# A change to a kernel

A Trainium2 kernel in raw Bass. Each change is traced through the code before it is run; then its result is given, and at the end why.

## The inputs

From the reference program:

~~~python
D_MODEL = 1024
BATCH = 1
SEQ = 256
DEPTH = 1
EPS = 1e-6
NEG = -1e30
A_HEADS = 8
A_KV_HEADS = 2
A_HEAD_DIM = 64
WINDOW = 128
BLOCK = 128
N_BUCKETS = 32
MAX_DISTANCE = 128
B_HEADS = 8
Q_LORA = 384
KV_LORA = 256
NOPE_DIM = 64
ROPE_DIM = 32
V_DIM = 64
ROPE_THETA = 10000.0
A_WIDTH = A_HEADS * A_HEAD_DIM
B_WIDTH = B_HEADS * V_DIM
MIX_WIDTH = A_WIDTH + B_WIDTH
IN_SPLITS = (A_WIDTH, A_KV_HEADS * A_HEAD_DIM, A_KV_HEADS * A_HEAD_DIM, Q_LORA, KV_LORA, ROPE_DIM)
IN_WIDTH = sum(IN_SPLITS)
N_EXPERTS = 16
EXPERT_FF = 1024
CAPACITY_FACTOR = 2
DEPTH_2 = 2
N_MIXERS = 2
S5_GROUP = 16
S5_GROUPS = D_MODEL // S5_GROUP
S5_STATE = 64
S5_CHUNK = 128
DT_MIN = 1e-3
DT_MAX = 1e-1
FOX_HEADS = 16
FOX_HEAD_DIM = D_MODEL // FOX_HEADS
Q_BLOCK = 128
FGATE_B_LO = 2.0
FGATE_B_HI = 6.0
D_FF = 2816
CONV_W = 3
N_S5 = (DEPTH_2 + 1) // 2
N_FOX = DEPTH_2 // 2
_drawn_inputs = setup_inputs
def setup_inputs(seed=0):
    out = dict(first_inputs(seed))
    for name, value in second_inputs(seed + 1).items():
        if name != "x":
            out[name + "_2"] = value
    return out
def setup_inputs(seed=0):
    import zlib
    import numpy as np
    out = dict(_drawn_inputs(seed))
    spreads = {}
    factors = {'a_sink': 8.0,
     'norm_g_2': 8.0,
     'ada_b_2': 5.599,
     's5_lam_re_2': 64.0,
     's5_lam_im_2': 64.0,
     's5_log_dt_2': 64.0,
     's5_b_re_2': 64.0,
     's5_b_im_2': 64.0,
     's5_c_re_2': 64.0,
     's5_c_im_2': 64.0,
     'ffn_conv_b_2': 8.0,
     'final_g_2': 32.78}
    for name, (base, spread) in spreads.items():
        noise = np.random.default_rng([zlib.crc32(name.encode()), seed]).standard_normal(out[name].shape)
        drawn = base * np.exp(spread * noise) if base else spread * noise
        out[name] = __import__('jax').numpy.asarray(drawn.astype(out[name].dtype))
    for name, factor in factors.items():
        out[name] = (out[name] * factor).astype(out[name].dtype)
    return out
~~~

## The kernel

This version passes the check below. Parts that the changes do not touch are left out, as marked.

~~~python
from contextlib import ExitStack
import concourse.bass as bass
import numpy as np
from concourse import mybir
F32 = mybir.dt.float32
I32 = mybir.dt.int32
F32R = mybir.dt.float32r
ALU = mybir.AluOpType
ACT = mybir.ActivationFunctionType
AX = mybir.AxisListType
ds = bass.ds
P = 128
D = 1024
T = 256
NT = T // P
NC = D // P
# ... lines 17 to 34 left out
Z_COLS = [(0, 512), (512, 512), (1024, Z_W - 1024)]
LINE = 2 * T - 1
NE = 16
CAP = 2 * T // NE
S5G, S5C, S5P = 64, 16, 64
PAIRS = S5G // 2
SL = 4
TJ = T // SL
FH, FD = 16, 64
DFF = 2816
NF = DFF // P
LAYERS = 4
SLOTS = 6
SLOT = 4096
STEPS = 6
# ... lines 50 to 52 left out
    at = 0
# ... lines 54 to 60 left out
ROWS = {"qr": (0, 32), "kr": (32, 32), "sink": (64, 8), "all": (0, 72)}
CONST = {"ident": (0, 128), "ones": (128, 128), "mask": (256, 256), "sel4": (512, 32), "sel1": (544, 1),
# ... lines 63 to 98 left out
def weight_plan():
    order, slot_of, nth, before, high_slot = [], {}, {}, {}, {}
    uses, holds, at = [0] * SLOTS, [None] * SLOTS, 0
    def load(name, n=1, times=1, to=None, first=None, high=None):
        nonlocal at
        at = at if to is None else to
        first = sum(k[0] == name for k in order) if first is None else first
        for i in range(first, first + n):
            order.append((name, i))
            slot_of[name, i], nth[name, i], before[name, i] = at, uses[at], [holds[at]]
            holds[at] = (name, i)
            uses[at] += times
            at = (at + 1) % SLOTS
            if high is not None:
                high_slot[name, i] = high
                before[name, i].append(holds[high])
                holds[high] = (name, i)
# ... lines 116 to 126 left out
    load("ada", 1, to=0)
    load("ada", 1, to=2)
# ... lines 129 to 167 stand in the diff
        return "z_mm", 2 * (i + 1)
    if name == "ada":
# ... lines 170 to 176 left out
    if name == "s5":
        return ("s5out_mm", i - 1) if i >= 4 else (("u_mm", "glu_mm")[i // 2], 2 * (i % 2 + 1))
# ... lines 179 to 186 stand in the diff
          s5_in, s5_glu, s5_out, braw, craw, fox_in, fox_out, up0, dn0, up1, dn1, final_g, out):
    order, slot_of, nth_of, before, high_slot = weight_plan()
    line_dram = nc.dram_tensor("bias_line", [AH, BANK], F32).ap()
    sums_dram = nc.dram_tensor("forget_sums", [FH, T], F32).ap()
    with ExitStack() as ctx:
        def sb(name, shape, dt=F32):
            return ctx.enter_context(nc.sbuf_tensor(name, shape, dt))
        sems = {}
        def S(name):
            if name not in sems:
                sems[name] = ctx.enter_context(nc.semaphore(name))
            return sems[name]
        ps = ctx.enter_context(nc.psum_tensor("ps", [P, 8, BANK], F32))
        with nc.sbuf_tensor("ring", [P, SLOTS, SLOT], F32) as ring:
# ... lines 201 to 203 left out
        with nc.sbuf_tensor("XH", [P, 2 * NT * D], F32) as XH:
# ... lines 205 to 209 left out
        kc = sb("kc", [P, CONST["all"][1]])
        pc = sb("pc", [P, COLS["all"][1]])
        pr = sb("pr", [P, ROWS["all"][1]])
        rb = sb("rb", [BUCKETS + 1, AH])
        wr = sb("wr", [P, NC, NE])
        wf = sb("wf", [P, NC, FH])
        zb = sb("zb", [1, BANK], mybir.dt.bfloat16)
        modraw = sb("modraw", [P, LAYERS, 24])
        mod = sb("mod", [P, LAYERS, 24])
        gsc = sb("gsc", [P, LAYERS, NC])
        silz = sb("silz", [P, NC, STEPS + 31])
# ... lines 221 to 224 left out
        adaS = sb("adaS", [P, 2, BANK])
        WN = 21520
        with nc.sbuf_tensor("W", [P, WN], F32) as W:
# ... lines 228 to 239 left out
        def C(name, i=0):
            a, n = COLS[name]
            assert i < n
            return pc[:, a + i:a + i + 1]
# ... lines 244 to 249 left out
        ident = K("ident")
# ... lines 251 to 256 left out
        kTa = kTa_[:, 0:T]
# ... lines 258 to 289 left out
        (O_, Bt_, E_, Kc_, Gs, Us, Ys, xe_, Gw_, ScT, aT_, sT, Ck_, Bx_, Bc_, ta_, tb_, PW_, NP_, OW_) = carve(
            PAIRS * 2 * SL * S5C, NC * 2 * SL * S5P, PAIRS * 2 * TJ, NC * SL * S5C, D, D, D, NC * CAP, NT * P, T,
            NC * CAP, NC * CAP, PAIRS * 2 * S5C, 2 * SL * P, 2 * SL * 4 * S5C, 320, 320, 2 * 5 * PAIRS, 5 * PAIRS,
            4 * 2 * 5 * S5C)
# ... lines 294 to 302 left out
        Ck = Ck_.rearrange("p (r k c) -> p r k c", r=PAIRS, k=2)
# ... lines 304 to 326 left out
        at = 12800
# ... lines 328 to 348 left out
        to = Bt_[:, 0:1024].rearrange("p (s k q j) -> p s k q j", s=2, k=2, q=4)
# ... lines 350 to 355 left out
        at = 2 * NC * T
        uh, ul = (split_part(at + i * 4096, 4096, "p (b a n) -> p b a n", b=2, a=2) for i in range(2))
        at += 2 * 4096
        dh, dl = (split_part(at + i * 2 * D, 2 * D, "p (b n) -> p b n", b=2) for i in range(2))
# ... lines 360 to 365 left out
        fg = kc[:, CONST["mask"][0]:CONST["mask"][0] + D]
# ... lines 367 to 377 left out
        (_, fqT_, fkT_, fv_, nf_, ft_, PT2_, Rf_) = carve(NC * T, NC * T, NC * T, NT * D, FH * 384, 4 * T, 2 * BANK,
                                                          BANK)
# ... lines 380 to 388 left out
        ft = ft_.rearrange("p (k t) -> p k t", k=4)
# ... lines 390 to 395 stand in the diff
            act.wait_ge(filled_sem[slot_of[name]], filled_at(*name))
            for half in halves:
                a = slice(half * SLOT // 2, (half + 1) * SLOT // 2)
                act.activation(ringr[:, high_slot[name], a], ring[:, slot_of[name], a], ACT.Copy
                               ).then_inc(S("w_high"), 1)
# ... lines 401 to 407 left out
        filled_sem = [S(f"slot{i}_filled") for i in range(SLOTS)]
        N_PARAMS = 4
        IDENT = CONST["ident"][1]
# ... lines 411 to 447 left out
        block = ctx.enter_context(nc.Block())
        @block.sync
        def _(sp):
            for t in range(NT):
                sp.dma_start(X[:, t, :], x[0, t * P:(t + 1) * P, :]).then_inc(S(f"x{t}_loaded"), 16)
            def begin(name, i):
                for past in before[name, i]:
                    if past:
                        sem, value = released(*past)
                        sp.wait_ge(S(sem), value)
                return slot_of[name, i]
            def load(s, n, src):
                sp.dma_start(ring[:, s, 0:n], src).then_inc(filled_sem[s], 16)
            expert_src = (w_gate, w_up, w_down)
            def block(w, i):
                return w[ds(i, 1)].rearrange("a p n -> p (a n)")
            def expert(e, j):
# ... lines 465 to 500 stand in the diff
                            for j in range(2):
                                sp.wait_ge(S("expert_mm"), e * SLOTS + (j + 1))
                                expert(e + 1, j)
                        for j in range(2, SLOTS):
                            sp.wait_ge(S("expert_mm"), (NE - 2) * SLOTS + j + 1)
# ... lines 506 to 519 stand in the diff
            for t in range(NT):
                sp.wait_ge(S("final"), t + 1)
                sp.dma_start(out[0, t * P:(t + 1) * P, :], XN[:, t, :]).then_inc(S("out_written"), 16)
            sp.wait_ge(S("out_written"), 16 * NT)
        @block.tensor
        def _(pe):
            def filled(name, i, more=0):
                s = slot_of[name, i]
                pe.wait_ge(filled_sem[s], filled_at(name, i, more))
                return ring[:, s, :]
            def mm(o, l, r, a, z_, **kw):
                return pe.matmul(o, l, r, start=a, stop=z_, skip_group_check=True, **kw)
# ... lines 532 to 539 left out
            def ht_ready(k):
                pe.wait_ge(S("ht_act"), k + 3)
                pe.wait_ge(S("ht_dve"), k + 3)
            def first_ready(k):
                pe.wait_ge(S("ht_act"), 2 * k + 3)
# ... lines 545 to 567 stand in the diff
                for half in range(2):
                    pe.wait_ge(S(f"w_low{half}"), APART.index((name, i)) + 1)
# ... lines 570 to 595 left out
            def gate_rows(layer, banks):
                for c in range(NC):
# ... lines 598 to 603 stand in the diff
            for c in range(NC):
                for t in range(NT):
                    last = pe.transpose(ps[:, c // 2, (c % 2) * T + t * P:(c % 2) * T + t * P + P],
# ... lines 607 to 617 stand in the diff
                    pe.wait_ge(S("line_loaded"), 32)
# ... lines 619 to 638 left out
            for t in range(NT):
                for i in range(4):
                    last = pe.transpose(ps[:, t, i * P:i * P + P], z[:, t, i * P:i * P + P], ident)
# ... lines 642 to 648 stand in the diff
# ... lines 649 to 740 left out
            def attention(first, last_, beside):
                scores(first)
                scores(first + 1)
                for s in range(first, last_):
# ... lines 745 to 752 left out
# ... lines 753 to 760 stand in the diff
            ada_product(1)
# ... lines 762 to 812 left out
            for s in range(4, 8):
# ... lines 814 to 821 left out
                else:
                    wo_group(4)
                    wo_group(5)
                    pe.wait_ge(S("sq_summed"), 2)
# ... lines 826 to 833 stand in the diff
# ... lines 834 to 852 left out
            pe.wait_ge(S("ht_dve"), 2)
# ... lines 854 to 857 left out
# ... lines 858 to 876 stand in the diff
                    last = mm(ps[:, bank, 0:(e1 - e0) * CAP], rows_, GallR[:, t, e0 * CAP:e1 * CAP],
# ... lines 878 to 887 left out
# ... lines 888 to 904 stand in the diff
# ... lines 905 to 910 left out
                    last.then_inc(S("expert_mm"), 1)
# ... lines 912 to 918 left out
# ... lines 919 to 927 stand in the diff
                        last = mm(ps[:, 4, s_ * T + f * CAP:s_ * T + f * CAP + CAP], src[:, f * P:f * P + P],
# ... lines 929 to 963 left out
            for b in range(2):
                expert(0, b)
# ... lines 966 to 980 stand in the diff
# ... lines 981 to 996 left out
            def far(ct):
                pe.wait_ge(S("st_ready"), 2 * ct + 2)
                pe.wait_ge(S("rot_out"), ct + 1)
                for n in range(SL):
                    for k in range(2):
                        for q in range(4):
                            last = mm(ps[32 * q:32 * q + 32, 4 + ct % 2, n * TJ:n * TJ + TJ],
                                      Cst[:, ct % 2, q, k * SL + n, :], xst[:, ct % 2, q, k, 0:TJ], False, k == 1,
                                      tile_position=(0, 32 * q))
                last.then_inc(S("cy_mm"), 1)
            def glu(i, half):
# ... lines 1008 to 1031 stand in the diff
            glu(1, 1)
# ... lines 1033 to 1051 left out
            def ffn(k, turned):
# ... lines 1053 to 1096 left out
                up(NF // 2 - 1, 1)
# ... lines 1098 to 1112 stand in the diff
                wh, wl = (ringr[:, s, :].rearrange("p (c n) -> p c n", c=NC)
                          for s in (high_slot["fox", 4 + n], slot_of["fox", 4 + n]))
                for c in range(c0, c1):
                    if t == 0 and c % 4 == 0:
                        pe.wait_ge(S(f"w_low{c // 4}"), APART.index(("fox", 4 + n)) + 1)
# ... lines 1118 to 1162 left out
        def _(act):
# ... lines 1164 to 1175 stand in the diff
# ... lines 1176 to 1201 left out
            def features_high(k, t, high):
                r = slice(t * P, t * P + P)
                act.wait_ge(S("ht_wide"), 2 * (k - 1) + t + 1)
                act.activation(high[:, 4:8, r], HT[:, 4:8, r], ACT.Copy).then_inc(S("ht_high"), 1)
            def both_halves(k, r, layer, high):
# ... lines 1207 to 1209 left out
                for t in range(NT):
# ... lines 1211 to 1223 stand in the diff
                act.wait_ge(S("max_ready"), s + 1)
                scale = float(BQ) ** -0.5 if 2 <= u < 4 else 1.0
# ... lines 1226 to 1251 left out
                act.wait_ge(filled_sem[raw], filled_at("w_in", n))
# ... lines 1253 to 1307 left out
            qa_copied(0)
# ... lines 1309 to 1316 stand in the diff
                act.activation(cT[:, j, :], ps[:, (5, 2, 3)[j // 2], (j % 2) * T:(j % 2) * T + T], ACT.Copy,
                               scale=C("cq", j) if j < 3 else C("ckv", j - 3)).then_inc(S("c_copied"), 1)
# ... lines 1319 to 1400 left out
            for c in range(NC):
# ... lines 1402 to 1410 stand in the diff
                act.wait_ge(S("expert_mm"), at(6, 2))
                act.activation(Gs.rearrange("p (b n) -> p b n", b=2), ps[:, 0:2, :],
# ... lines 1413 to 1418 stand in the diff
                    for c in range(NC):
                        act.wait_ge(S("xe_mm"), 8 + c + 1)
                        act.activation(xeA[:, c, 2 * CAP:], ps[:, 5 + c % 2, 0:(NE - 2) * CAP], ACT.Copy,
                                       scale=C("ln2", c)).then_inc(S("xe_copied"), 1)
                if b:
                    act.wait_ge(S("table_mm"), i + 1)
                    act.activation(Bt_[:, i * BANK:i * BANK + BANK] if isinstance(i, int) else Bt_[:, ds(i * BANK, BANK)],
                                   ps[:, 7, :], ACT.Copy).then_inc(S("bt_copied"), 1)
                act.wait_ge(S("expert_mm"), at(6, 6))
                act.activation(Ys[:, 0:BANK], ps[:, 5, :], ACT.Copy).then_inc(S("y0_copied"), 1)
# ... lines 1429 to 1462 left out
            for j in range(4):
                act.wait_ge(S("u_mm"), j + 1)
                for c in range(2):
# ... lines 1466 to 1484 stand in the diff
# ... lines 1485 to 1497 left out
                               ACT.Sigmoid).then_inc(S("glu_sig"), 1)
# ... lines 1499 to 1516 stand in the diff
                row_squares(turned, 0, None, "x_gated", 8 * k + 2)
# ... lines 1518 to 1553 left out
            row_squares(3, 0, None, "x_gated", 6)
# ... lines 1555 to 1561 stand in the diff
                               ACT.Copy, scale=float(FD) ** -0.5).then_inc(S("fq_copied"), 1)
# ... lines 1563 to 1592 left out
            for s in range(8, 16):
# ... lines 1594 to 1602 left out
                if s in (11, 12):
                    apart_high(act, 13, (s - 11,))
# ... lines 1605 to 1611 stand in the diff
# ... lines 1612 to 1615 left out
        def _(pool):
# ... lines 1617 to 1657 left out
# ... lines 1658 to 1664 stand in the diff
# ... lines 1665 to 1685 left out
# ... lines 1686 to 1691 stand in the diff
# ... lines 1692 to 1694 left out
            pool.wait_ge(S("expert_mm"), 2)
# ... lines 1696 to 1739 left out
        def _(v):
# ... lines 1741 to 1810 left out
            def win_low(n, half):
                raw, high, m = slot_of["w_in", n], high_slot["w_in", n], NC // 2 * Z_COLS[n][1]
                a = slice(half * m, half * m + m)
                v.wait_ge(S("row_w_high"), 2 * n - 1 + half)
                tt(ringr[:, raw, a], ring[:, raw, a], ringr[:, high, a].bitcast(F32), ALU.subtract
# ... lines 1816 to 1823 stand in the diff
# ... lines 1824 to 1845 left out
            for t in range(NT):
# ... lines 1847 to 1852 stand in the diff
# ... lines 1853 to 2123 left out
            def modulation(kept, a, b):
                v.wait_ge(S("ada_kept"), kept)
                own(tt(mod[:, a:b, :], modraw[:, a:b, :],
                       CC("adab").rearrange("p (l n) -> p l n", l=LAYERS)[:, a:b], ALU.add))
                own(ts(gsc[:, a:b, :], mod[:, a:b, 8:16], 1.0, None, ALU.add))
                tt(gsc[:, a:b, :], gsc[:, a:b, :], CC("norm").rearrange("p (l n) -> p l n", l=LAYERS)[:, a:b],
                   ALU.mult).then_inc(S("mod_ready"), 1)
# ... lines 2131 to 2150 left out
            t0 = ckt_.rearrange("p (r c) -> p r c", c=S5C)
            own(tt(Ck[:, :, 0, :], cr_[:, 0], kr_, ALU.mult))
            own(tt(t0, cr_[:, 1], ki_, ALU.mult))
# ... lines 2154 to 2161 stand in the diff
                for t in range(NT):
                    last = ts(Gw[:, t, :], K("slot"), posT[:, t, ds(i * 2 + b, 1)], aff[:, t, ds(i * 2 + b, 1)],
                              ALU.is_equal, ALU.mult)
                last.then_inc(S("gw_ready"), 1)
                v.wait_ge(S("expert_mm"), at(6, 4))
                v.tensor_copy(Us.rearrange("p (b n) -> p b n", b=2), ps[:, 2:4, :]).then_inc(S("u_copied"), 1)
                v.wait_ge(S("silu_done"), at(1, 1))
                tt(aT_, sT, ps[:, 4, T:2 * T], ALU.mult).then_inc(S("act_ready"), 1)
                if b:
                    v.wait_ge(S("table_mm"), i + 1)
                    kc_ = Kc_[:, ds(i * (SL * S5C), SL * S5C)]
                    stt(kc_[:, 0:S5C], K("mask16"), pc[:, ds(i + COLS["s5d"][0], 1)], ps[:, 0, 0:S5C], ALU.mult,
                        ALU.add)
                    v.tensor_copy(kc_[:, S5C:SL * S5C], ps[:, 0, S5C:SL * S5C]).then_inc(S("kc_copied"), 1)
                v.wait_ge(S("expert_mm"), at(6, 6))
                v.tensor_copy(Ys[:, BANK:D], ps[:, 6, :]).then_inc(S("y1_copied"), 1)
                v.wait_ge(S("x_added"), at(4, 4))
                for j, k in enumerate((0, 2, 1, 3)):
                    v.wait_ge(S("scatter_mm"), at(4, j + 1))
                    xs_part = X[:, k % 2, BANK * (k // 2):BANK * (k // 2) + BANK]
                    tt(xs_part, xs_part, ps[:, k, :], ALU.add).then_inc(S("x_added"), 1)
# ... lines 2183 to 2239 left out
            apart_low(v, 3, 0)
# ... lines 2241 to 2247 stand in the diff
                v.wait_ge(S("glu_sig"), j + 1)
# ... lines 2249 to 2255 left out
            v.wait_ge(S("gate_copied"), 1)
# ... lines 2257 to 2267 stand in the diff
                up_low(0, 0)
# ... lines 2269 to 2342 left out
            for j in range(FH // 2):
                pair = nf[:, 2 * j:2 * j + 2, :]
                own(tt(pair[:, :, T:T + P], pair[:, :, 0:P], K("mask")[:, P:T].unsqueeze(1).to_broadcast([P, 2, P]),
                       ALU.add))
# ... lines 2347 to 2352 stand in the diff
                v.wait_ge(S("row_high"), 2 + u - 3)
# ... lines 2354 to 2365 left out
            ffn(1, 4, 3, 5, fox_added, lambda: None)
# ... lines 2367 to 2373 stand in the diff
def kernel(**inputs):
# ... lines 2375 to 2406 left out
        "ak": column(np.tile(a["a_k_norm_g"], (1, 2))),
# ... lines 2408 to 2412 left out
    braw = np.stack([a[n][0].reshape(PAIRS, P, S5C).transpose(1, 0, 2) for n in ("s5_b_re_2", "s5_b_im_2")], 1)
# ... lines 2414 to 2421 left out
        "wrt": tiles(a["w_router"][0]), "wff": tiles(a["fox_w_in_2"][0][:, 3 * D:]),
# ... lines 2423 to 2442 left out
~~~

## The check

Each version is built for the chip and then run in the instruction-level simulator with its race detector on. The run must end, and the outputs must be finite and agree with the reference within bounds. A version can fail by a data race, a semaphore race, a deadlock, NaN or inf, wrong values, a read of memory that it has not written, or a refusal by the build. The simulator fills memory that was never written with NaN and refuses most reads of bytes that still belong to an earlier tile.

## Change 1, to the kernel above

~~~diff
--- before.py
+++ after.py
@@ -129,39 +129,34 @@
     load("w_o", 2, to=4)
     load("ada", 1, to=1)
     load("ada", 1, to=3)
-    load("ada", 1, to=2)
-    load("ada", 1, to=0)
+    load("expert", 1, NE - 1, to=2, first=0)
     load("ada", 1, to=1)
+    load("expert", 1, NE - 1, to=0, first=1)
     load("ada", 1, to=3)
-    load("ada", 1, to=2)
-    load("ada", 1, to=0)
     for i, slot in ((2, 4), (3, 5), (4, 1), (5, 3)):
         load("expert", 1, NE, to=slot, first=i)
-    load("expert", 1, NE - 1, to=2, first=0)
-    load("expert", 1, NE - 1, to=0, first=1)
     load("s5", 1, to=2, high=0)
     load("ada", 2, to=4)
     load("s5", 1, to=1, high=3)
     load("ada", 2, to=4)
     load("s5", 1, to=2, high=0)
-    for slot in (1, 3, 1):
-        load("ada", 1, to=slot)
+    load("ada", 2, to=4)
+    load("s5", 1, to=1, high=3)
+    for _ in range(3):
+        load("ada", 2, to=4)
     load("s5", 1, to=4, high=5)
-    for slot in (3, 1, 3, 1, 3):
-        load("ada", 1, to=slot)
-    load("s5", 1, to=1, high=3)
     load("s5", 1, to=2, high=0)
-    load("up0", 1, NF // 2, to=4)
-    load("down0", 1, NF // 2, to=5)
-    load("up0", 1, NF // 2, to=1)
-    load("down0", 1, NF // 2, to=3)
-    for i in range(8):
+    load("up0", 1, 0, to=1)
+    load("down0", 1, 0, to=3)
+    load("ada", 2, to=4)
+    load("fox", 1, to=2, high=0)
+    load("ada", 1, to=1)
+    load("ada", 1, to=3)
+    for i in range(1, 8):
         raw, high = ((2, 0), (4, 5), (1, 3))[i % 3]
         load("fox", 1, to=raw, high=high)
-    load("up1", 1, NF // 2, to=1)
-    load("up1", 1, NF // 2, to=3)
-    load("down1", 1, NF // 2, to=2)
-    load("down1", 1, NF // 2, to=0)
+    load("up1", 1, 0, to=1)
+    load("down1", 1, 0, to=3)
     return order, slot_of, nth, before, high_slot
 def released(name, i):
     if name == "w_in":
@@ -179,8 +174,9 @@
     if name == "fox":
         return ("fox_mm", (2, 4, 6, 8, 11, 12)[i]) if i < 6 else ("foxout_mm", i - 3)
     k = int(name[-1])
-    return name[:-1] + "_mm", NF * k + NF - 1 + i
-ADA_FIRST = 12
+    return name[:-1] + "_low", NF * (k + 1)
+SESSIONS = [(0, 0, 6), (1, 0, 2), (1, 2, 6), (2, 0, 6), (3, 0, 2), (3, 2, 6)]
+SESSION_OF = [k for k, (_, a, b) in enumerate(SESSIONS) for _ in range(a, b)]
 TURN_BANKS = {1: ((0, 2), (1, 3)), 2: ((2, 3), (0, 1)), 3: ((2, 3), (0, 1)), 4: ((4, 5), (0, 1))}
 ROOTED = {2: 2, 3: 3, 4: 5, 5: 6, 6: 8}
 def build(nc, x, cons, cols, rows, relb, wrt, wff, bf16z, w_in, w_qb, w_kvb, w_o, w_gate, w_up, w_down, ada_w,
@@ -390,6 +386,11 @@
         PT2 = PT2_.rearrange("p (b n) -> p b n", b=2)
         def filled_at(name, i, more=0):
             return more * 16 + 16 * (nth_of[name, i] + 1)
+        def ffn_raw(name, k, b):
+            n = 2048 if name == "up" else 1024
+            return ring[:, slot_of[f"{name}{k}", 0], b * n:b * n + n]
+        def ffn_filled(eng, name, k, b, i):
+            eng.wait_ge(S(f"{name}{b}_filled"), i * 16 + 16 * (NF // 2 * k + 1))
         APART = [("s5", i) for i in range(6)] + [("fox", i) for i in range(8)]
         def apart_high(act, n, halves=(0, 1)):
             name = APART[n]
@@ -465,36 +466,51 @@
                 load(slot_of["expert", j], SLOT, block(expert_src[j // 2], e * 2 + j % 2))
             def ffn_tiles(k, i, first):
                 for b in range(2):
-                    for name, n, src, parts in ((f"up{k}", 2048, (up0, up1)[k], ("up_low",)),
-                                                (f"down{k}", 1024, (dn0, dn1)[k], ("down_low",))):
-                        if first:
-                            s = begin(name, b)
-                        else:
-                            s = slot_of[name, b]
-                            for part in parts:
-                                sp.wait_ge(S(part), i * 2 + (NF * k + b - 1))
-                        load(s, n, src[ds(i * 2 + b, 1)].rearrange("a p n -> p (a n)"))
+                    for name, n, src in (("up", 2048, (up0, up1)[k]), ("down", 1024, (dn0, dn1)[k])):
+                        if not first:
+                            sp.wait_ge(S(f"{name}_low"), i * 2 + (NF * k + b - 1))
+                        elif b == 0:
+                            begin(f"{name}{k}", 0)
+                        sp.dma_start(ffn_raw(name, k, b), src[ds(i * 2 + b, 1)].rearrange("a p n -> p (a n)")
+                                     ).then_inc(S(f"{name}{b}_filled"), 16)
             for name, i in order:
                 if name == "w_in":
                     a, n = Z_COLS[i]
                     s = begin(name, i)
-                    load(s, NC * n, w_in[:, NC * a:NC * a + NC * n])
+                    if i == 0:
+                        h = NC // 2 * n
+                        sp.dma_start(ring[:, s, 0:h], w_in[:, 0:h]).then_inc(S("w_in_half"), 16)
+                        sp.dma_start(ring[:, s, h:2 * h], w_in[:, h:2 * h]).then_inc(filled_sem[s], 16)
+                        sp.dma_start(rb[:, :], relb).then_inc(S("line_loaded"), 16)
+                        sp.dma_start(kc[:, IDENT:], cons[:, IDENT:]).then_inc(S("line_loaded"), 16)
+                    else:
+                        load(s, NC * n, w_in[:, NC * a:NC * a + NC * n])
+                    if i == 2:
+                        sp.dma_start(pr[:, :], rows.partition_broadcast(P)).then_inc(S("params"), 16)
+                        sp.dma_start(wr[:, :, :], wrt).then_inc(S("params"), 16)
+                        sp.dma_start(wf[:, :, :], wff).then_inc(S("params"), 16)
+                        sp.dma_start(zb[:, :], bf16z).then_inc(S("params"), 16)
                 elif name == "ada":
                     load(begin(name, i), SLOT, block(ada_w, i))
-                    if i == 8:
-                        sp.wait_ge(S("qkb_turned"), 4)
-                        sp.dma_start(O_, block(w_gate, 0)).then_inc(S("first_loaded"), 16)
+                    if i == 7:
+                        sp.wait_ge(S("scores_mm"), 8)
+                        sp.wait_ge(S("sq_summed"), 3)
+                        sp.dma_start(E_, block(w_gate, 3)).then_inc(S("first_loaded"), 16)
                 elif name == "qkvb":
                     load(begin(name, i), (3 * 768, 2 * 1024)[i], (w_qb, w_kvb)[i])
                 elif name == "w_o":
                     load(begin(name, i), SLOT, block(w_o, i))
                 elif name == "expert":
                     begin(name, i)
-                    expert(0 if i > 1 else 1, i)
-                    if i == 3:
-                        sp.dma_start(E_, block(w_gate, 1)).then_inc(S("first_loaded"), 16)
+                    expert(0, i)
                     if i == 1:
-                        with sp.Fori(1, NE - 1) as e:
+                        sp.wait_ge(S("qkb_turned"), 4)
+                        sp.dma_start(O_, block(w_gate, 2)).then_inc(S("first_loaded"), 16)
+                    if i == 5:
+                        for j in range(SLOTS):
+                            sp.wait_ge(S("expert_mm"), j + 1)
+                            expert(2 if j < 2 else 1, j)
+                        with sp.Fori(2, NE - 1) as e:
                             for j in range(2, SLOTS):
                                 sp.wait_ge(S("expert_mm"), e * SLOTS + (j + 1 - SLOTS))
                                 expert(e, j)
@@ -506,14 +522,14 @@
                             expert(NE - 1, j)
                 elif name == "s5":
                     load(begin(name, i), SLOT, block((s5_in, s5_glu, s5_out)[i // 2], i % 2))
-                elif name == "up0" and i == 0:
+                elif name == "up0":
                     ffn_tiles(0, 0, True)
                 elif name == "fox":
                     load(begin(name, i), SLOT, block(fox_in, i) if i < 6 else block(fox_out, i - 6))
                     if i == 0:
                         with sp.Fori(1, NF // 2) as i2:
                             ffn_tiles(0, i2, False)
-                elif name == "up1" and i == 0:
+                elif name == "up1":
                     ffn_tiles(1, 0, True)
                     with sp.Fori(1, NF // 2) as i2:
                         ffn_tiles(1, i2, False)
@@ -545,23 +561,24 @@
                 pe.wait_ge(S("ht_low0"), 2 * k)
             def second_ready(k):
                 pe.wait_ge(S("ht_dve"), 2 * k + 3)
-            def ada_product(n):
-                m = n % STEPS
+            def ada_product(n, bank=7):
+                m, k = n % STEPS, SESSION_OF[n]
+                _, m0, m1 = SESSIONS[k]
                 w = filled("ada", n).rearrange("p (c n) -> p c n", c=NC)
                 if n == 0:
                     pe.wait_ge(S("silu_c"), 1)
-                elif m == 0:
-                    pe.wait_ge(S("ada_copied"), n // STEPS)
-                    pe.wait_ge(S("ada_kept"), n // STEPS)
+                elif m == m0:
+                    pe.wait_ge(S("ada_copied"), k)
+                    pe.wait_ge(S("ada_kept"), k)
                 for c in range(NC):
                     j = c % 4
-                    last = mm(ps[32 * j:32 * j + 32, 7, :], silz[:, c, STEPS - 1 - m:STEPS + 31 - m], w[:, c, :],
-                              m == 0 and c < 4, m == STEPS - 1 and c >= 4, tile_position=(0, 32 * j))
+                    last = mm(ps[32 * j:32 * j + 32, bank, :], silz[:, c, STEPS - 1 - m:STEPS + 31 - m], w[:, c, :],
+                              m == m0 and c < 4, m == m1 - 1 and c >= 4, tile_position=(0, 32 * j))
                 last.then_inc(S("ada_mm"), 1)
-            def ada_turn(layer):
-                pe.wait_ge(S("ada_copied"), layer + 1)
-                for k in range(4):
-                    last = mm(ps[:, 7, STEPS * k:STEPS * k + STEPS], adaS[:, layer % 2, k * P:k * P + P],
+            def ada_turn(k, at=0):
+                pe.wait_ge(S("ada_copied"), k + 1)
+                for q in range(4):
+                    last = mm(ps[:, 7, at + STEPS * q:at + STEPS * q + STEPS], adaS[:, k % 2, q * P:q * P + P],
                               K("sel4")[:, 0:STEPS], True, True)
                 last.then_inc(S("ada_turned"), 1)
             def parts(name, i):
@@ -598,6 +615,10 @@
                     last = mm(ps[:, banks[c // 4], (c % 4) * P:(c % 4) * P + P],
                               mod[:, layer, 16 + c:17 + c].to_broadcast([P, P]), ident, True, True)
                 last.then_inc(S("gate_mm"), 1)
+            pe.wait_ge(S("silz_zero"), 1)
+            zeros = silz[:, :, :].rearrange("p c m -> p (c m)")
+            for _ in range(4):
+                mm(ps[:, 7, 0:NC * (STEPS + 31)], zeros[:, 0:P], zeros, True, True)
             pe.wait_ge(S("ident_loaded"), 16)
             for t in range(NT):
                 pe.wait_ge(S(f"x{t}_loaded"), 16)
@@ -607,11 +628,16 @@
                                         X[:, t, c * P:c * P + P], ident)
                 if c % 2:
                     last.then_inc(S("xn_turned"), 1)
-            wz = filled("w_in", 0).rearrange("p (c n) -> p c n", c=NC)
+            for _ in range(2):
+                mm(ps[:, 7, 0:P], ident, ident, True, True)
+            wz = ring[:, slot_of["w_in", 0], :].rearrange("p (c n) -> p c n", c=NC)
+            pe.wait_ge(S("w_in_half"), 16)
             pe.wait_ge(S("ht_act"), 1)
-            pe.wait_ge(S("ht_dve"), 1)
             for t in range(NT):
                 for c in range(NC):
+                    if t == 0 and c == NC // 2:
+                        filled("w_in", 0)
+                        pe.wait_ge(S("ht_dve"), 1)
                     last = mm(ps[:, 4 + t, :], HT[:, c, t * P:t * P + P], wz[:, c, :], c == 0, c == 7)
                 last.then_inc(S("z_mm"), 1)
                 if t == 0:
@@ -642,7 +668,7 @@
                 last.then_inc(S("qa_turned"), 1)
             for t in range(NT):
                 last = pe.transpose(ps[:, 4, t * P:t * P + P], z[:, t, Z_K:Z_K + P], ident)
-            last.then_inc(S("ka_turned"), 1)
+            last.then_inc(S("qa_turned"), 1)
             def c_turn():
                 pe.wait_ge(S("latent_normed"), 2)
                 for j in range(5):
@@ -753,8 +779,7 @@
                     pe.wait_ge(S("r_copied"), s + 1)
                     outputs(2 * s)
                     outputs(2 * s + 1)
-            pe.wait_ge(S("qa_copied"), 2)
-            pe.wait_ge(S("ka_copied"), 1)
+            pe.wait_ge(S("qa_copied"), 3)
             pe.wait_ge(S("line_spread"), 16)
             scores(0)
             c_turn()
@@ -826,8 +851,6 @@
                     square_sums(1, 1, (0,))
                 if s == 4:
                     ada_turn(0)
-                elif s > 5:
-                    ada_product(s)
                 pe.wait_ge(S("r_copied"), s + 1)
                 outputs(2 * s)
                 outputs(2 * s + 1)
@@ -858,19 +881,17 @@
             logits(0, 4, 8)
             ht_ready(0)
             logits(1, 0, 8).then_inc(S("route_mm"), 1)
-            ada_product(8)
+            ada_product(6)
             pe.wait_ge(S("routed"), 2)
             for t in range(NT):
                 last = pe.transpose(ps[0:NE, 4, t * P:t * P + P], aff[:, t, :], ident)
             last.then_inc(S("route_mm"), 1)
-            for n in (9, 10):
-                ada_product(n)
+            ada_product(7)
             pe.wait_ge(S("routed"), 3)
             for t in range(NT):
                 last = pe.transpose(ps[:, 0, t * NE:t * NE + NE], aft[0:NE, 3, t * P:t * P + P],
                                     K("ident")[0:NE, 0:NE])
             last.then_inc(S("route_mm"), 1)
-            ada_product(11)
             def gather(c, bank, part, e0, e1):
                 for t in range(NT):
                     rows_ = xgh[:, c, t, :] if part == "high" else xgl[:, t * D + c * P:t * D + c * P + P]
@@ -888,17 +909,17 @@
             pe.wait_ge(S("xe_copied"), 1)
             gather(7, 0, "high", 0, 2)
             gather(7, 0, "low", 0, 2)
-            ada_turn(1)
             pe.wait_ge(S("xe_copied"), 8)
-            pe.wait_ge(S("ada_kept"), ADA_FIRST // STEPS)
             def expert(i, b):
                 def at(per, add):
                     return i * (2 * per) + (b * per + add)
                 def grouped(j, lhs, bank, first):
                     if j > 1:
                         w = filled("expert", j, i * 2 + b)
-                    elif isinstance(i, int) and i * 2 + b == 0:
-                        pe.wait_ge(S("first_loaded"), 16 * (j + 1))
+                    elif isinstance(i, int) and b == 0:
+                        w = filled("expert", j)
+                    elif isinstance(i, int):
+                        pe.wait_ge(S("first_loaded"), 32)
                         w = (O_, E_)[j]
                     else:
                         w = filled("expert", j, i * 2 + (b - 1))
@@ -919,9 +940,13 @@
                 for j in range(4):
                     grouped(j, rows_[:, 4 * (j % 2):4 * (j % 2) + 4, :], 2 * (j // 2), j % 2 == 0)
                 pe.wait_ge(S("gw_ready"), at(1, 1))
+                if early and b == 0:
+                    pe.wait_ge(S("ada_copied"), 2)
                 for t in range(NT):
                     last = pe.transpose(ps[:, 7, t * P:t * P + P], Gw[:, t, :], ident)
                 last.then_inc(S("sct_mm"), 1)
+                if early and b == 0:
+                    ada_turn(1, T)
                 for s_, (src, sem) in enumerate(((Gs, "g_copied"), (Us, "u_copied"))):
                     pe.wait_ge(S(sem), at(1, 1))
                     for f in range(NC):
@@ -966,15 +991,15 @@
             with pe.Fori(1, NE // 2) as i:
                 for b in range(2):
                     expert(i, b)
-            ada_product(ADA_FIRST)
+            ada_product(8)
             turn(1, 0)
             turn(1, 1)
-            ada_product(ADA_FIRST + 1)
+            ada_product(9)
             first_ready(1)
             features("s5", 0, XNr, s5l, (4, 5), "u_mm", turned=1)
-            ada_product(ADA_FIRST + 2)
+            ada_product(10)
             features("s5", 1, XNr, s5l, (6, 3), "u_mm")
-            ada_product(ADA_FIRST + 3)
+            ada_product(11)
             def bu(ct):
                 pe.wait_ge(S("u_copied5"), 4)
                 pe.wait_ge(S("st_ready"), 2 * ct + 1)
@@ -1008,24 +1033,25 @@
                 features("s5", 2 + i, XNr, yl, (2 * i, 2 * i + 1), "glu_mm", halves=(half,))
             bu(0)
             near(0)
+            ada_turn(2)
             bu(1)
-            ada_product(ADA_FIRST + 4)
+            ada_product(12)
             for ct in range(NC):
                 far(ct)
-                if ct in (1, 7):
-                    ada_turn(2 + ct // 7)
+                if ct in (5, 7):
+                    ada_turn(ct // 2 + 1)
                 if ct + 2 < NC:
                     bu(ct + 2)
                 if ct + 1 < NC:
                     near(ct + 1)
-                    ada_product(ADA_FIRST + 5 + ct)
+                    ada_product(13 + ct)
                 if ct == 6:
                     pe.wait_ge(S("rot_in"), NC)
                     pe.wait_ge(S("y_low"), 1)
                     glu(0, 0)
             glu(1, 0)
             pe.wait_ge(S("mod_ready"), 1)
-            pe.wait_ge(S("ada_kept"), LAYERS)
+            pe.wait_ge(S("ada_kept"), 5)
             gate_rows(0, (6, 7))
             pe.wait_ge(S("y_low"), 2)
             glu(0, 1)
@@ -1098,15 +1124,22 @@
                 down(NF // 2 - 1, 0)
                 down(NF // 2 - 1, 1, True)
             ffn(0, 2)
+            pe.wait_ge(S("x_gated"), 5)
+            ada_product(20, 4)
+            ada_product(21, 4)
             turn(3, 0)
             turn(3, 1)
+            ada_product(22, 4)
+            ada_product(23, 4)
             first_ready(3)
             features("fox", 0, XNr, foxl, (0, 1), "fox_mm", turned=3)
+            ada_turn(5)
             for c in range(NC):
                 last = mm(ps[0:FH, 4, 0:T], wf[:, c, :], HT[:, c, :], c == 0, c == NC - 1)
             last.then_inc(S("nf_mm"), 1)
             features("fox", 1, XNr, foxl, (2, 3), "fox_mm")
             pe.wait_ge(S("F_parts"), 1)
+            pe.wait_ge(S("ada_kept"), 6)
             for i in range(2):
                 features("fox", 2 + i, XNr, foxl, (4 + 2 * i, 5 + 2 * i), "fox_mm")
             def values(n, t, bank, c0, c1):
@@ -1164,12 +1197,6 @@
             own = Chain(act, "act_own")
             act.dma_start(kc[:, 0:IDENT], cons[:, 0:IDENT]).then_inc(S("ident_loaded"), 16)
             act.dma_start(pc[:, :], cols).then_inc(S("cols_loaded"), 16)
-            act.dma_start(rb[:, :], relb).then_inc(S("line_loaded"), 16)
-            act.dma_start(kc[:, IDENT:], cons[:, IDENT:]).then_inc(S("line_loaded"), 16)
-            act.dma_start(pr[:, :], rows.partition_broadcast(P)).then_inc(S("params"), 16)
-            act.dma_start(wr[:, :, :], wrt).then_inc(S("params"), 16)
-            act.dma_start(wf[:, :, :], wff).then_inc(S("params"), 16)
-            act.dma_start(zb[:, :], bf16z).then_inc(S("params"), 16)
             def warmed():
                 own(act.activation(warm[:, :], ident[:, 0:1], ACT.Sqrt))
             def root(k, before, value, scratch):
@@ -1211,13 +1238,14 @@
                     features_in(k, t, layer, high)
                 for t in range(NT):
                     features_high(k, t, high)
-            def ada_copy(layer):
-                act.wait_ge(S("ada_mm"), STEPS * (layer + 1))
-                act.activation(adaS[:, layer % 2, :], ps[:, 7, :], ACT.Copy).then_inc(S("ada_copied"), 1)
-            def ada_keep(layer):
-                act.wait_ge(S("ada_turned"), layer + 1)
-                act.activation(modraw[:, layer, :].rearrange("p (m k) -> p k m", k=4),
-                               ps[:, 7, 0:4 * STEPS].rearrange("p (k m) -> p k m", k=4), ACT.Copy
+            def ada_copy(k, bank=7):
+                act.wait_ge(S("ada_mm"), SESSION_OF.index(k) + SESSION_OF.count(k))
+                act.activation(adaS[:, k % 2, :], ps[:, bank, :], ACT.Copy).then_inc(S("ada_copied"), 1)
+            def ada_keep(k, at=0):
+                layer, m0, m1 = SESSIONS[k]
+                act.wait_ge(S("ada_turned"), k + 1)
+                act.activation(modraw[:, layer, 4 * m0:4 * m1].rearrange("p (m k) -> p k m", k=4),
+                               ps[:, 7, at:at + 4 * STEPS].rearrange("p (k m) -> p k m", k=4)[:, :, m0:m1], ACT.Copy
                                ).then_inc(S("ada_kept"), 1)
             def exponentials(s):
                 u, t, half, n = half_unit(s)
@@ -1309,8 +1337,8 @@
             act.wait_ge(S("z_var"), 2)
             act.activation(rs13[:, :, 10:13], ss13[:, :, 10:13], ACT.Sqrt).then_inc(S("z_std"), 1)
             qa_copied(1)
-            act.wait_ge(S("ka_turned"), 1)
-            act.activation(kTa[:, :], ps[:, 4, 0:T], ACT.Copy, scale=C("ak")).then_inc(S("ka_copied"), 1)
+            act.wait_ge(S("qa_turned"), 3)
+            act.activation(kTa[:, :], ps[:, 4, 0:T], ACT.Copy, scale=C("ak")).then_inc(S("qa_copied"), 1)
             own(act.activation(warm[:, :], ident[:, 0:1], ACT.Exp))
             for j in range(5):
                 act.wait_ge(S("c_turned"), j // 2 + 1)
@@ -1402,9 +1430,6 @@
                 act.wait_ge(S("xe_mm"), c + 1)
                 act.activation(xe01[:, c, :], ps[:, c % 7, 0:2 * CAP], ACT.Copy, scale=C("ln2", c)
                                ).then_inc(S("xe_copied"), 1)
-            ada_keep(1)
-            act.wait_ge(S("ada_kept"), ADA_FIRST // STEPS)
-            act.dma_start(adaS[:, :, :].rearrange("p k n -> p (k n)"), braw).then_inc(S("b_loaded"), 16)
             def expert(i, b):
                 def at(per, add):
                     return i * (2 * per) + (b * per + add)
@@ -1413,6 +1438,10 @@
                                ACT.Copy).then_inc(S("g_copied"), 1)
                 act.wait_ge(S("sct_mm"), at(1, 1))
                 act.activation(ScT[:, :], ps[:, 7, 0:T], ACT.Copy).then_inc(S("sct_copied"), 1)
+                if isinstance(i, int) and b == 0:
+                    ada_keep(1, T)
+                    act.wait_ge(S("ada_kept"), 2)
+                    act.dma_start(adaS[:, :, :].rearrange("p k n -> p (k n)"), braw).then_inc(S("b_loaded"), 16)
                 act.wait_ge(S("sum_mm"), at(1, 1))
                 act.activation(sT[:, :], ps[:, 4, 0:T], ACT.Silu).then_inc(S("silu_done"), 1)
                 if isinstance(i, int) and b == 1:
@@ -1466,19 +1495,22 @@
                     last = act.activation(uP[:, 2 * j + c, :, :],
                                           ps[:, (4, 5, 6, 3)[j], c * T:c * T + T].rearrange("p (j i) -> p i j", i=SL), ACT.Copy)
                 last.then_inc(S("u_copied5"), 1)
-                if j in (1, 3):
-                    apart_high(act, 2, (j // 2,))
+                if j == 1:
+                    apart_high(act, 2, (0,))
+            ada_copy(2)
+            apart_high(act, 2, (1,))
+            ada_keep(2)
             for ct in range(NC):
                 if ct + 2 < NC:
                     bst(ct + 2)
-                if ct in (1, 7):
-                    ada_copy(2 + ct // 7)
+                if ct in (5, 7):
+                    ada_copy(ct // 2 + 1)
                 act.wait_ge(S("cy_mm"), ct + 1)
                 act.activation(HT[:, ct, :].rearrange("p (j i) -> p i j", i=SL),
                                ps[:, 4 + ct % 2, 0:T].rearrange("p (i j) -> p i j", i=SL), ACT.Gelu_apprx_tanh
                                ).then_inc(S("y_copied"), 1)
-                if ct in (1, 7):
-                    ada_keep(2 + ct // 7)
+                if ct in (5, 7):
+                    ada_keep(ct // 2 + 1)
                 if ct + 2 < NC:
                     cst(ct + 2)
                 if ct == 4:
@@ -1499,18 +1531,16 @@
             apart_high(act, 5)
             def ffn(k, turned, layer, roots, beside):
                 def up_high(i, b, first=False):
-                    name = f"up{k}"
-                    act.wait_ge(filled_sem[slot_of[name, b]], filled_at(name, b, i))
+                    ffn_filled(act, "up", k, b, i)
                     if not first:
                         act.wait_ge(S("up_mm"), i * 2 + (NF * k + b - 1))
-                    act.activation(uh[:, b], ring[:, slot_of[name, b], 0:2048].rearrange("p (a n) -> p a n", a=2),
-                                   ACT.Copy).then_inc(S("up_high"), 1)
+                    act.activation(uh[:, b], ffn_raw("up", k, b).rearrange("p (a n) -> p a n", a=2), ACT.Copy
+                                   ).then_inc(S("up_high"), 1)
                 def down_high(i, b, first=False):
-                    name = f"down{k}"
-                    act.wait_ge(filled_sem[slot_of[name, b]], filled_at(name, b, i))
+                    ffn_filled(act, "down", k, b, i)
                     if not first:
                         act.wait_ge(S("down_mm"), i * 2 + (NF * k + b - 1))
-                    act.activation(dh[:, b, :], ring[:, slot_of[name, b], 0:D], ACT.Copy
+                    act.activation(dh[:, b, :], ffn_raw("down", k, b), ACT.Copy
                                    ).then_inc(S("down_high"), 1)
                 warmed()
                 up_high(0, 0, True)
@@ -1555,7 +1585,9 @@
             for n in range(2):
                 row_squares(3, 1, n, "x_gated", 7 + n)
             both_halves(3, 4, 2, XNr)
+            ada_copy(5, 4)
             apart_high(act, 7)
+            ada_keep(5)
             for j in range(4):
                 act.wait_ge(S("fox_mm"), j + 1)
                 act.activation(fqT[:, 2 * j:2 * j + 2, :], ps[:, j, :].rearrange("p (c t) -> p c t", c=2),
@@ -1605,7 +1637,7 @@
             spread_copied(15)
             fox_high(7)
             act.wait_ge(S("scores_mm"), 16)
-            act.dma_start(fg, final_g.partition_broadcast(P)).then_inc(S("fg_loaded"), 16)
+            act.dma_start(fg, final_g.partition_broadcast(P)).then_inc(S("params"), 16)
             ffn(1, 4, 3, 5, lambda: None)
             warmed()
             row_squares(5, 0, None, "x_gated", 14)
@@ -1658,7 +1690,7 @@
             own(tt(mag4[:, :], mag[:, :], mag[:, :], ALU.mult))
             own(tt(mag4[:, :], mag4[:, :], mag4[:, :], ALU.mult))
             pool.wait_ge(S("b_loaded"), 16)
-            pool.wait_ge(S("ck_ready"), 1)
+            pool.wait_ge(S("mod_ready"), 1)
             def table(ct):
                 r = slice(4 * ct, 4 * ct + 4)
                 def power(x, n):
@@ -1686,6 +1718,8 @@
                 tt(t1, out(0), power(NP, 5), ALU.mult)
                 own(tt(t2, out(1), power(PW[:, 0], 5), ALU.mult))
                 own(tt(ow[:, 1], t1, t2, ALU.subtract))
+                if ct == 0:
+                    pool.wait_ge(S("expert_mm"), 7)
                 pool.tensor_copy(O_[:, ct * BANK:ct * BANK + BANK].rearrange("p (m n) -> p m n", n=SL * S5C),
                                  OW_.rearrange("p (m n) -> p m n", n=5 * S5C)[:, :, S5C:5 * S5C]
                                  ).then_inc(S("table_ready"), 1)
@@ -1816,8 +1850,6 @@
                    ).then_inc(S("row_w_low"), 1)
             win_low(1, 0)
             win_low(1, 1)
-            v.wait_ge(S("line_loaded"), 32)
-            v.wait_ge(S("params"), 16 * N_PARAMS)
             ts(aqs[:, :], C("aq"), float(AD) ** -0.5, None, ALU.mult).then_inc(S("aqs_ready"), 1)
             zsq = W[:, 9024:9024 + NT * Z_W].rearrange("p (t n) -> p t n", t=NT)
             def squares(n, heads):
@@ -1847,6 +1879,8 @@
                 for k, (a, b) in enumerate(((Z_CQ, Z_CKV), (Z_CKV, Z_KR), (Z_KR, Z_W))):
                     last = v.tensor_reduce(ss13[:, t, 10 + k:11 + k], zsq[:, t, a:b], AX.X, ALU.add)
             own(last)
+            v.wait_ge(S("line_loaded"), 32)
+            v.wait_ge(S("params"), 16 * N_PARAMS)
             own(tt(ss13[:, :, 10:13], ss13[:, :, 10:13],
                    K("inv13")[:, 10:13].unsqueeze(1).to_broadcast([P, NT, 3]), ALU.mult))
             ts(ss13[:, :, 10:13], ss13[:, :, 10:13], EPS, None, ALU.add).then_inc(S("z_var"), 1)
@@ -2154,8 +2188,8 @@
             own(tt(Ck[:, :, 0, :], Ck[:, :, 0, :], t0, ALU.subtract))
             own(tt(Ck[:, :, 1, :], cr_[:, 0], ki_, ALU.mult))
             own(tt(t0, cr_[:, 1], kr_, ALU.mult))
-            tt(Ck[:, :, 1, :], Ck[:, :, 1, :], t0, ALU.add).then_inc(S("ck_ready"), 1)
-            modulation(ADA_FIRST // STEPS, 0, 1)
+            tt(Ck[:, :, 1, :], Ck[:, :, 1, :], t0, ALU.add)
+            modulation(1, 0, 1)
             def expert(i, b):
                 def at(per, add):
                     return i * (2 * per) + (b * per + add)
@@ -2241,7 +2275,7 @@
             apart_low(v, 2, 1)
             y_low(1)
             apart_low(v, 3, 1)
-            modulation(LAYERS, 1, LAYERS)
+            modulation(4, 1, 3)
             apart_low(v, 4, 0)
             apart_low(v, 4, 1)
             for j in range(4):
@@ -2257,11 +2291,11 @@
             def ffn(k, turned, layer, roots, added, beside):
                 def up_low(i, b):
                     v.wait_ge(S("up_high"), i * 2 + (NF * k + b + 1))
-                    tt(ul[:, b, :, :], ring[:, slot_of[f"up{k}", b], 0:2 * D].rearrange("p (a n) -> p a n", a=2),
+                    tt(ul[:, b, :, :], ffn_raw("up", k, b).rearrange("p (a n) -> p a n", a=2),
                        uh[:, b, :, :].bitcast(F32), ALU.subtract).then_inc(S("up_low"), 1)
                 def down_low(i, b):
                     v.wait_ge(S("down_high"), i * 2 + (NF * k + b + 1))
-                    tt(dl[:, b, :], ring[:, slot_of[f"down{k}", b], 0:D], dh[:, b, :].bitcast(F32),
+                    tt(dl[:, b, :], ffn_raw("down", k, b), dh[:, b, :].bitcast(F32),
                        ALU.subtract).then_inc(S("down_low"), 1)
                 added(0, 0)
                 added(0, 1)
@@ -2347,6 +2381,7 @@
                 tt(pair[:, :, 0:T], pair[:, :, 0:T], K("mask").unsqueeze(1).to_broadcast([P, 2, T]), ALU.add
                    ).then_inc(S("nf_ready"), 1)
             v.wait_ge(S("nf_ready"), FH // 2)
+            modulation(6, 3, 4)
             def fox_low(u):
                 _, t, half, _ = half_unit(2 * u)
                 a, c = slice(t * P, t * P + P), slice(4 * half, 4 * half + 4)
@@ -2367,7 +2402,7 @@
             row_var(6, 0)
             row_var(6, 1).then_inc(S("var_ready"), 1)
             row_inverse(6, 0, NT, 1)
-            v.wait_ge(S("fg_loaded"), 16)
+            v.wait_ge(S("params"), 16 * (N_PARAMS + 1))
             for t in range(NT):
                 stt(XN[:, t, :], X[:, t, :], rs[:, t:t + 1], fg, ALU.mult, ALU.mult).then_inc(S("final"), 1)
 _OUTS = [((1, T, D), "float32")]
~~~

### Trace

1. Hunks in order, contents only.
   - `weight_plan`: ada 6 and 7 go to slots 1 and 3, experts 0 and 1 to slots 2 and 0 earlier; the ffn tiles stay in slots 1 and 3; the other ada loads move.
   - `released`, `SESSIONS`, `SESSION_OF`: six ada sessions of 6, 2, 4, 6, 2, 4 products.
   - `ffn_raw`, `ffn_filled`: two tiles per slot, new semaphores `up0_filled` and so on.
   - SP: w_in 0 in two halves; constant DMAs move here from ACT; `E_` and `O_` receive w_gate blocks 3 and 2; expert refills change.
   - PE: `ada_product` gains a bank, `ada_turn` a column offset; warm-up matmuls on bank 7; split waits for z; `ka_turned` becomes `qa_turned` 3; `expert` gains an early `ada_turn(1, T)`; ada products are renumbered, the last four in bank 4.
   - ACT: `ada_copy`, `ada_keep` by session; keep 1 inside expert 0; the `braw` DMA after it; `final_g` counts on `params`.
   - Pool: waits `mod_ready` for `ck_ready`, `expert_mm` 7 before `O_`.
   - DVE: constant waits later, modulation in three parts, ffn reads through `ffn_raw`.

2. Ada count. Old loads before the experts were 12 by `ADA_FIRST = 12`: six in the hunk, two after w_o, two at slots 0 and 2, so two in left-out lines. New: 6, then 6 and 7, then 8-11, 12-13, 14-19, 20-21, 22, 23. Total 24, and the sessions sum to 24. The PE calls follow: 6, 7, 8-11, 12, 13 to 19 for ct 0 to 6, then 20 to 23. The numbering agrees.

3. Session arithmetic. Session 2 is `(1, 2, 6)`: m runs 2..5, start at m = 2 for c < 4, one start per 32-row quadrant. `silz[:, c, 5-m:37-m]` puts the value on row m, zeros elsewhere. The turn writes 6 columns for each q; the keep takes `[:, :, 2:6]` into `modraw[:, 1, 8:24]`. Shapes [P, 4, 4] on both sides. `modulation(4, 1, 3)` needs sessions 0 to 3, which hold layers 1 and 2; layer 3 follows with kept 6. Closed.

4. Do the expert loads match their waits? Slot 2 receives e = 0, then e = 2..15, 15 loads for `NE - 1`. PE for e = 0 waits `filled("expert", j)`; e = 1 reads `(O_, E_)` after `first_loaded` 32, blocks 2 and 3, which are e*2 and e*2+1; e = 2 uses more = 1; e = 15 uses more = 14. Slots 4, 5, 1, 3 get 16 loads. SP after e = 0: waits `expert_mm` 1..6. In the loop e = 2, j = 2 waits 9, which is e = 1's third group; j = 0 waits 13, then loads e = 3. The last trip e = 14 loads e = 15. Consistent.

5. Could SP stall PE? `E_` waits `scores_mm` 8 and `sq_summed` 3 after ada 7 was issued. The scores need only loads issued before it. Expert 4 waits for ada 6 in slot 1, whose product precedes the experts on PE. No cycle shows in printed lines.

6. ffn tiles. Up tiles are 2048 wide at b*2048, down 1024 at b*1024, inside SLOT 4096. The wait on first load is `i*16 + 16*(11k + 1)`: k = 0 gives 16 to 176, k = 1 starts at 192. Each b has its own semaphore. Fits. Release `up_low` 22(k+1) covers DVE; ACT's high copy precedes each low.

7. w_in half. PE reads c 0..3 after `w_in_half` and `ht_act`, c 4..7 after the filled wait and `ht_dve`. The ring columns match 4*512. Which engine writes which half of HT first is in left-out lines; the later `first_ready` and `second_ready` split the same way.

8. Warm-up. PE reads all of `silz` after `silz_zero`. Who increments that, and does the silu write to `silz` come after the read? Both are left out. Nothing printed orders that ACT write behind PE; an open doubt.

9. Bank 7 in expert 0. PE:
   `last = pe.transpose(ps[:, 7, t * P:t * P + P], Gw[:, t, :], ident)`, `last.then_inc(S("sct_mm"), 1)`, then `ada_turn(1, T)`. The latter waits `ada_copied` 2, already met before the transposes, and issues four matmuls to `ps[:, 7, 256:280]`. ACT waits `sct_mm` 1 and reads `ps[:, 7, 0:T]`. Does any wait stand between? PE does not wait for `sct_copied` before the turn, and ACT does not wait for `ada_turned` 2 until after the ScT copy. So a PE write and an ACT read use one bank over all four quadrants, unordered. The columns are disjoint, but the Trainium skill's page "PSUM — Partial Sum Buffer" says that a different address in the same bank and quadrant still collides. This is a bank conflict.

10. Is the timing such that they meet? ACT has only the Gs copy before it. If that is already done, the copy starts at the increment, exactly when the four matmuls issue; otherwise the turn may finish first. No order is guaranteed either way.

11. Pool and `E_`. Before, e = 0 was the reader and `pool.wait_ge(S("expert_mm"), 2)` stood for the end of both reads. Now e = 1 reads `E_` until `expert_mm` 8. The new wait is 7, enough for `O_` only. If Pool writes `E_` in the left-out lines with no later wait, that is a second race. The writer is not printed.

12. `ck_ready` removal: `mod_ready` 1 is a later DVE increment on a strict FIFO engine, so Ck is covered. `params` 80 comes after all four earlier increments and the fifth. Closed.

13. Bank 4 late: products 20..23 start after `x_gated` 5; the nf matmuls come after `ada_turn(5)` waited `ada_copied` 6; banks 6 and 7 are rewritten after `ada_kept` 6. Ordered, granted that the ffn left its first output in bank 4, which is not printed.

14. Weighing. Counts, slots and values hold. The unordered bank 7 pair of step 9 rests wholly on printed lines and comes first among the well-supported faults; steps 8 and 11 are possible races of the same class. The forecast is a data race, with a pass left possible if the detector judges disjoint columns as harmless.

Verdict before the run: it fails with a data race (chance of passing: 35 in 100).

### Result

The version failed with a data race.

~~~text
PsumBankConflict: PSUM bank conflict (core 0): Activation READ(ps) and the earlier PE WRITE(ps) both use PSUM bank 7, partitions 0-31, and nothing orders them: the earlier instruction is PE instruction #593 and engine Activation is only synchronized with PE instructions through #589.
Prior Instruction I-1129 :  PE Matmult out=[dt.float32@ps_set+3858:[[4096, 128], [1, 6]]] in=[dt.float32@kc_set+512:[[1377, 128], [1, 6]], dt.float32@adaS_set+896:[[1024, 128], [1, 128]]] start_tensor_calc=True stop_tensor_calc=True tile_size=(128, 128) tile_position=(0, 0)  update:S[ada_turned]++1
Current Instruction I-4622 : ACT Activation wait:S[sct_mm]>=1 out=[dt.float32@W_set+16384:[[21520, 128], [1, 256]]] in=[dt.float32@ps_set+3584:[[4096, 128], [1, 256]], 0, 1, 0] func=ActivationFunctionType.Copy  update:S[sct_copied]++1
~~~

## Trying a fix

Step 9 found this: PE #593, the last `ada_turn(1, T)` matmul, against ACT's `ScT` copy, ordered only through transpose #589. Placing the turn before the transposes makes `sct_mm` cover it. Step 11's possible `E_` race is covered too: its reads now end at `expert_mm` 8.

~~~diff
--- before.py
+++ after.py
@@ -942,10 +942,8 @@
                 pe.wait_ge(S("gw_ready"), at(1, 1))
                 if early and b == 0:
-                    pe.wait_ge(S("ada_copied"), 2)
+                    ada_turn(1, T)
                 for t in range(NT):
                     last = pe.transpose(ps[:, 7, t * P:t * P + P], Gw[:, t, :], ident)
                 last.then_inc(S("sct_mm"), 1)
-                if early and b == 0:
-                    ada_turn(1, T)
                 for s_, (src, sem) in enumerate(((Gs, "g_copied"), (Us, "u_copied"))):
                     pe.wait_ge(S(sem), at(1, 1))
@@ -1727,5 +1725,5 @@
                 for m in steps:
                     doubled(m)
-            pool.wait_ge(S("expert_mm"), 2)
+            pool.wait_ge(S("expert_mm"), 8)
             table(0)
             pool.wait_ge(S("xe_copied"), 16)
~~~

The turn keeps its own wait for `ada_copied` 2, and its columns from T on are untouched by the transposes. `sct_mm` then follows both, and `ada_keep(1, T)` still ends before `silu_done`, hence before bank 7 is reused. Pool's wait for 8 should not deadlock, since table products follow the second group of expert 1. Left-out writers and races hidden behind the first report are the remaining risk, so a pass is likely but not sure. Chance of passing: 72 in 100.

The patched version passed the check.

The run confirms that the moved turn closes the bank 7 conflict; the patched version was not run on a chip. That edit cures the fault and gives up issuing the transposes ahead of the turn. The Pool edit rests on a guess at left-out writes to `E_`: it may be needed or only hold Pool back from `expert_mm` 2 to 8. The forecast's reuse of bank 7 and its place for the table products also rest partly on left-out lines.

## Why change 1 failed

The deciding rule, from the PSUM skill page and the message, is that two engines on one bank and quadrant conflict whatever the address unless something orders their accesses. Each matmul into the bank must therefore either be covered by the increment that the reader waits for, or wait for the read to end; the last turn did neither. In the first kernel `ada_turn(1)` stood before the experts, and PE waited for `ada_kept` before entering them.

On a chip an overlap raises `PSUM_COLLISION` and mostly returns wrong data; whether these two overlap there was not run.

The trace in hindsight. The trace's forecast was right, for the reported cause, and step 9 decided it.

Step 1 is false where it says "the ffn tiles stay in slots 1 and 3": before, `up0` and `down0` used slots 4, 5, 1 and 3, and `up1` and `down1` used 1, 3, 2 and 0.

Steps 8, 11 and 13 left doubts on unprinted lines: the writer of `silz`, Pool's write to `E_`, and the earlier use of bank 4. The patched version keeps the lines of steps 8 and 13, so the checker finds no fault there; that says nothing about a chip. It changes Pool's wait, so its pass does not settle whether step 11 was a race. Step 5 rested on an unprinted view of what the scores need.

To carry over. When a matmul into a PSUM bank is moved behind the increment that releases another engine to read that bank, check that the reader's semaphore covers the moved matmul too, or that the matmul waits for the read to end; disjoint columns of the bank do not separate them where both touch the same quadrant.
